# A change to a kernel

A Trainium2 kernel in Tile. Each change is traced through the code before it is run; then its result is given, and at the end why.

## The inputs

From the reference program:

~~~python
D_MODEL = 1024
BATCH = 1
SEQ = 2048
DEPTH = 1
DEC_BATCH = 8
DEC_SEQ = 1
PAST_LEN = 2048
PAGE_SIZE = 128
D_A = 512
HD_A = 64
H_A = D_A // HD_A
KV_A = 2
G_A = H_A // KV_A
WINDOW = 128
N_BUCKETS = 32
MAX_DIST = 128
D_B = 512
H_B = 8
DH_B = D_B // H_B
CHUNK_B = 128
D_C = 512
H_C = 4
DK_TOT = D_C // 2
DK_C = DK_TOT // H_C
DV_C = D_C // H_C
GLA_RANK = 16
GLA_TAU = 16.0
GLA_CHUNK = 64
D_MIX = D_A + D_B + D_C
EPS = 1e-6
NEG = -1e30
SPLITS = [D_A, KV_A * HD_A, KV_A * HD_A, D_A,
          D_B, D_B, D_B,
          DK_TOT, DK_TOT, D_C, D_C, GLA_RANK]
D_IN = sum(SPLITS)
kernel_name = "hymba_swa_gmlp_gla_step"
_first_inputs = setup_inputs
_narrow_inputs = setup_inputs
~~~

The reference program's inputs, by name, type and shape:

~~~text
x_prompt: float32 [1, 2048, 1024]
x_sample: float32 [8, 1, 1024]
state_swa_k: float32 [1, 8, 128, 2, 64]
state_swa_v: float32 [1, 8, 128, 2, 64]
state_gla: float32 [1, 8, 4, 64, 128]
rel_bias: float32 [32, 8]
norm_g: float32 [1, 1024]
w_in: float32 [1, 1024, 4368]
sinks: float32 [1, 8]
spatial_w: float32 [1, 8, 128, 128]
spatial_b: float32 [1, 8, 128]
chunk_ln_g: float32 [1, 512]
chunk_ln_b: float32 [1, 512]
gla_w_up: float32 [1, 16, 256]
gla_b_up: float32 [1, 256]
gla_norm_g: float32 [1, 512]
w_out: float32 [1, 1536, 1024]
final_norm_g: float32 [1024]
~~~

## The kernel

This version passes the check below. Parts that the changes do not touch are left out, as marked.

~~~python
import bisect
import math
from contextlib import ExitStack
import concourse.bass as bass
import concourse.tile as tile
from concourse import mybir
from concourse._compat import with_exitstack
from concourse.masks import make_identity
F32 = mybir.dt.float32
F16 = mybir.dt.float16
BF16 = mybir.dt.bfloat16
I32 = mybir.dt.int32
U32 = mybir.dt.uint32
AF = mybir.ActivationFunctionType
ALU = mybir.AluOpType
AX = mybir.AxisListType
PSUM = bass.MemoryType.PSUM
DRAM = bass.MemoryType.DRAM
SEQ = 2048
NB = 8
DM = 1024
DMIX = 1536
EPS = 1e-6
NCH = 8
CT = SEQ // NCH
NTILE = SEQ // 128
QS = 2.0 ** -15
PBIAS = 14.0 * math.log(2.0)
ETAB = 384
OFF = {}
# ... lines 31 to 35 left out
DIN = _o
@with_exitstack
def hybrid_step_kernel(ctx: ExitStack, tc: tile.TileContext, I, O):
    nc = tc.nc
    V, S, G, PE, SP = nc.vector, nc.scalar, nc.gpsimd, nc.tensor, nc.sync
    cst = ctx.enter_context(tc.tile_pool(name="cst", bufs=1))
    sm = ctx.enter_context(tc.tile_pool(name="sm", bufs=4))
    hp_ = ctx.enter_context(tc.tile_pool(name="hT", bufs=8))
    sl_ = ctx.enter_context(tc.tile_pool(name="slot", bufs=4))
    one = ctx.enter_context(tc.tile_pool(name="one", bufs=1))
    wk = ctx.enter_context(tc.tile_pool(name="wk", bufs=2))
    psp = ctx.enter_context(tc.tile_pool(name="psp", bufs=4, space=PSUM))
    psm = ctx.enter_context(tc.tile_pool(name="psm", bufs=4, space=PSUM))
    dr = ctx.enter_context(tc.tile_pool(name="dr", bufs=1, space=DRAM))
    cnt = [0]
    ONE = ("sinkc", "selc", "sw0", "sla", "slx", "sqd", "ski", "spr")
    TWO = ()
    VTB = 7
    FLD = 2.0
    MA0, MAD, MAS, MAP = 17, 6.5, 2.5, 21
    HT0, HTD, HTL = 22, 11, 18
    WB = {"pha": 1, "phb": 1, "yy": 6}
    def nm(s):
        cnt[0] += 1
        return f"{s}_{cnt[0]}"
    def small(shape, dt=F32, tag=None):
        w = 1
        for d in shape[1:]:
            w *= d
        return sm.tile(shape, dt, tag=tag or f"sm{w}", name=nm("sm"), bufs=1 if tag in ONE else 2 if tag in TWO else 8 if w <= 16 else 4)
    def pbank():
        return psp.tile([128, 512], F32, tag="pp", name=nm("pp"))
    def mbank():
        return psm.tile([128, 512], F32, tag="mx", name=nm("mx"))
    def hbuf(shape, dt):
        return hp_.tile(shape, dt, tag="hT", name=nm("hb"))
    def slot(shape, dt):
        return sl_.tile(shape, dt, tag="slot", name=nm("sl"))
    def w4(tag, shape, dt=F32):
        return wk.tile(shape, dt, tag=tag, name=nm(tag), bufs=WB.get(tag, 2))
    y_d = dr.tile([SEQ + NB, DMIX], F32, name="y_d")
    e_d = dr.tile([8, ETAB], F32, name="e_d")
    hs_d = dr.tile([16, DM], F16, name="hs_d")
    ys_d = dr.tile([16, DMIX], F16, name="ys_d")
    sp_d = dr.tile([NB, DIN], F32, name="sp_d")
    w_in = I["w_in"][0]
    w_out = I["w_out"][0]
    xp = I["x_prompt"][0]
    xs = I["x_sample"].rearrange("b t d -> (b t) d")
    ident = cst.tile([128, 128], F32, name="ident")
    ones = cst.tile([128, 128], F32, name="ones")
    upm = cst.tile([128, 128], F32, name="upm")
    gcol = cst.tile([128, 8], F32, name="gcol")
    gmax2 = cst.tile([128, 1], F32, name="gmax2")
    sinkb = cst.tile([128, 8], F32, name="sinkb")
    hs = cst.tile([128, 8, 32], F16, name="hs")
    selg = cst.tile([128, 8], F32, name="selg")
    LR = cst.tile([128, NTILE, 16], F32, name="LR")
    invs = cst.tile([128, 16], F32, name="invs")
    scal = cst.tile([128, 16], F32, name="scal")
    bup = cst.tile([128, 2], F32, name="bup")
    CHB = {1: 10, 2: 3, 4: 4}
    def chain(p, n):
        t = sm.tile([p, 8 * n], F32, tag=f"ch{n}", name=nm("ch"), bufs=CHB[n])
        return [t[:, i * n:(i + 1) * n] for i in range(8)]
    def rsqrt(ch, n):
        v, vh, y, b = ch[0], ch[1], ch[2], ch[3]
        V.tensor_scalar(out=vh, in0=v, scalar1=-0.5, scalar2=None, op0=ALU.mult)
        V.tensor_scalar(out=y.bitcast(I32), in0=v.bitcast(I32), scalar1=1, scalar2=None, op0=ALU.logical_shift_right)
        V.tensor_scalar(out=y.bitcast(I32), in0=y.bitcast(I32), scalar1=-1.0, scalar2=float(0x5F3759DF),
                        op0=ALU.mult, op1=ALU.add)
# ... lines 107 to 114 left out
    def pow2_scale(ch, base_inv, s_out, inv_out):
        T, e = ch[0].bitcast(I32), ch[1].bitcast(I32)
        V.tensor_scalar(out=e, in0=T, scalar1=24, scalar2=None, op0=ALU.logical_shift_right)
        si, ii = ch[2].bitcast(I32), ch[3].bitcast(I32)
        V.tensor_scalar(out=si, in0=e, scalar1=-1.0, scalar2=205.0, op0=ALU.mult, op1=ALU.add)
        V.tensor_scalar(out=ii, in0=e, scalar1=1.0, scalar2=float(base_inv), op0=ALU.mult, op1=ALU.add)
        V.tensor_scalar(out=s_out.bitcast(I32), in0=si, scalar1=23, scalar2=None, op0=ALU.logical_shift_left)
        V.tensor_scalar(out=inv_out.bitcast(I32), in0=ii, scalar1=23, scalar2=None, op0=ALU.logical_shift_left)
    SL = {}
    LOADP = {}
    INVI = {}
    def prep_slice(name, idx, cols, stage, dst, nload=1):
        n = sum(w for _, w in cols)
        inv = invs[:, idx:idx + 1]
        INVI[name] = inv
        st = {}
        def load_part(a, b):
            if "sg" not in st:
                st["sg"] = stage()
            for ap, k0, k1 in st["sg"]:
                lo, hi = max(a, k0), min(b, k1)
                c = 0
                for off, w in cols:
                    if lo < hi:
                        SP.dma_start(out=ap[:, lo - k0:hi - k0, c:c + w],
                                     in_=w_in[lo * 128:hi * 128, off:off + w].rearrange("(k p) n -> p k n", p=128))
                    c += w
        def load():
            for a in range(0, 8, 2):
                load_part(a, a + 2)
        def sq():
            st["dst"] = dst()
            SL[name] = st["dst"]
            acc = small([128, 4])
            for ap, k0, k1 in st["sg"]:
                for k in range(k0, k1, 2):
                    jk = st["dst"][:, 0, k:k + 2, :].bitcast(BF16)
                    S.activation(out=jk, in_=ap[:, k - k0:k - k0 + 2], func=AF.Square, accum_out=acc[:, k // 2:k // 2 + 1])
            st["acc"] = acc
        def sq2():
            acc = st["acc"]
            ps = mbank()
            tc.keep_in_program_order(PE.matmul(ps[:, 0:4], ones, acc, start=True, stop=True))
            ch = chain(128, 1)
            V.tensor_reduce(out=ch[5], in_=ps[:, 0:4], axis=AX.X, op=ALU.add)
            V.tensor_scalar(out=ch[0], in0=ch[5], scalar1=gmax2, scalar2=2e-20, op0=ALU.mult, op1=ALU.max)
            s = ch[4]
            pow2_scale(ch, 39, s, inv)
            gs = sm.tile([128, 8], F32, tag="gs", name=nm("gs"), bufs=3)
            V.tensor_scalar(out=gs, in0=gcol, scalar1=s, scalar2=None, op0=ALU.mult)
            st["gs"] = gs
        def split(a, b):
            def f():
                for ap, k0, k1 in st["sg"]:
                    for k in range(max(a, k0), min(b, k1)):
                        src = ap[:, k - k0, :]
                        hi = st["dst"][:, 0, k, :]
                        lo = st["dst"][:, 1, k, :]
                        gk = st["gs"][:, k:k + 1]
                        S.activation(out=hi, in_=src, func=AF.Copy, scale=gk)
                        V.scalar_tensor_tensor(out=lo, in0=src, scalar=gk, in1=hi, op0=ALU.mult, op1=ALU.subtract)
            return f
        LOADP[name] = [(lambda a=a: load_part(a, a + 2)) for a in range(0, 8, 2)]
        return [load, sq, sq2, split(0, 4), split(4, 8)]
    def stage_h(n):
        def f():
            return [(hbuf([128, 4, n], F32), 0, 4), (hbuf([128, 4, n], F32), 4, 8)]
        return f
    def stage_slot(n):
        def f():
            return [(slot([128, 8, n], F32), 0, 8)]
        return f
    def dst_slot(n):
        return lambda: slot([128, 2, 8, n], F16)
    def dst_one(n):
        return lambda: one.tile([128, 2, 8, n], F16, tag="s1", name=nm("s1"))
    hT = {}
    xst = {}
    def h_alloc(c):
        hT[c] = hbuf([128, 2, 8, CT], F16)
    def x_bufs(j):
        if not xst:
            xst[0], xst[1] = slot([128, 4096], F32), slot([128, 4096], F32)
        b = xst[j // 2][:, (j % 2) * 2048:(j % 2 + 1) * 2048]
        return b[:, 0:DM], b[:, DM:2 * DM].bitcast(F16).rearrange("p (a b) -> p a b", a=2)
    def x_load(t):
        xt, _ = x_bufs(t % 4)
        SP.dma_start(out=xt, in_=xp[t * 128:(t + 1) * 128, :])
    def norm_split(xt, xh, p):
        ch = chain(p, 1)
        S.activation(out=xh[:, 0, :].bitcast(BF16), in_=xt, func=AF.Square, accum_out=ch[4])
        q = 2.0 ** -20
        V.tensor_scalar(out=ch[0], in0=ch[4], scalar1=q / DM, scalar2=q * EPS, op0=ALU.mult, op1=ALU.add)
        rs = rsqrt(ch, 1)
        S.activation(out=xh[:, 0, :], in_=xt, func=AF.Copy, scale=rs)
        V.scalar_tensor_tensor(out=xh[:, 1, :], in0=xt, scalar=rs, in1=xh[:, 0, :], op0=ALU.mult, op1=ALU.subtract)
    def h_tile(t):
        c, j = divmod(t, 2)
        if j == 0:
            h_alloc(c)
        xt, xh = x_bufs(t % 4)
        norm_split(xt, xh, 128)
        for hl in range(2):
            SP.dma_start_transpose(out=hT[c][:, hl, :, j * 128:(j + 1) * 128], in_=xh[:, hl, :])
    def hs_prep():
        xt, xh = x_bufs(0)
        xt, xh = xt[:NB], xh[:NB]
        SP.dma_start(out=xt, in_=xs)
        norm_split(xt, xh, NB)
        for hl in range(2):
            SP.dma_start(out=hs_d[hl * 8:(hl + 1) * 8, :], in_=xh[:, hl, :])
        h16 = sm.tile([128, 8, 16], F16, tag="h16", name="h16", bufs=1)
        SP.dma_start_transpose(out=h16, in_=hs_d)
        G.memset(hs, 0.0)
        G.tensor_copy(out=hs[:, :, 0:16], in_=h16)
        V.tensor_reduce(out=selg, in_=ident.rearrange("p (g c) -> p c g", c=8), axis=AX.X, op=ALU.add)
    now = [0.0]
    EV = []
    def at(t, *fs):
        for f in fs:
            cnt[0] += 1
            bisect.insort(EV, (t, cnt[0], f))
    def tick(cols):
        now[0] += cols / 2400.0
        while EV and EV[0][0] <= now[0]:
            EV.pop(0)[2]()
    COST = {"unit_va": 24 * 144, "unit_k": 24 * CT, "unit_q": 24 * CT, "unit_qkc": 24 * CT, "unit_f": 36 * 512}
    PASSES = ((0, 0), (0, 1), (1, 0))
    def mm_col(name, c0, m, c):
        ps = pbank()
        w, h = SL[name], hT[c]
        n = 0
        for k in range(8):
            for wl, hl in PASSES:
                PE.matmul(ps[:m, :CT], w[:, wl, k, c0:c0 + m], h[:, hl, k, :], start=(n == 0), stop=(n == 23))
                n += 1
            tick(3 * CT)
        return ps
    def mm_tok(name, c0, n_, c, j):
        ps = pbank()
        w, h = SL[name], hT[c]
        n = 0
        for k in range(8):
            for hl, wl in PASSES:
                PE.matmul(ps[:, :n_], h[:, hl, k, j * 128:(j + 1) * 128], w[:, wl, k, c0:c0 + n_],
                          start=(n == 0), stop=(n == 23))
                n += 1
            tick(3 * n_)
        return ps
    scolA = cst.tile([128, 4, 8], F32, name="scolA")
    scolC = cst.tile([128, 4, 8], F32, name="scolC")
    slr = cst.tile([16, 8], F32, name="slr")
    def four_way(ps, n, lhs, ws):
        for i, w in enumerate(ws):
            g = 32 * (i % 4)
            PE.matmul(ps[g:g + 32, :n], lhs(i), w, start=(i < 4), stop=(i >= len(ws) - 4))
    def sample_proj(name, n, outs, keep=None):
        w = SL[name]
        inv = INVI[name]
        m = n % 128
        ps = mbank()
        four_way(ps, min(n, 512), lambda i: hs[:, i // 2, :], [w[:, i % 2, i // 2, 0:n] for i in range(16)])
        part = w4("yy", [128, 512])
        S.activation(out=part[:, :n], in_=ps[:, :n], func=AF.Copy, scale=inv)
        if keep is not None or m:
            p2 = mbank()
            cols = range(n // 128) if keep is not None else ()
            for ct in cols:
                PE.matmul(p2[:, ct * 8:ct * 8 + 8], part[:, ct * 128:(ct + 1) * 128], selg, start=True, stop=True)
            if keep is not None:
                V.tensor_copy(out=keep.rearrange("p a b -> p (a b)"), in_=p2[:, 0:32])
            if m:
                PE.matmul(p2[:m, 32:40], part[:, n - m:n], selg, start=True, stop=True)
                V.tensor_copy(out=slr, in_=p2[:m, 32:40])
        if outs:
            p3 = mbank()
            nf = n - m
            PE.matmul(p3[:8, :nf], selg, part[:, :nf], start=True, stop=True)
            row = w4("yy", [8, 512])
            S.copy(row[:, :nf], p3[:8, :nf])
            for a, b, off in outs:
                SP.dma_start(out=sp_d[:, off:off + b - a], in_=row[:, a:b])
    BM = {}
    def startup_consts():
        G.memset(ones, 1.0)
        make_identity(nc, ident)
        SP.dma_start(out=gcol, in_=I["norm_g"][0].rearrange("(k p) -> p k", p=128))
        gm = small([128, 1])
        V.tensor_reduce(out=gm, in_=gcol, axis=AX.X, op=ALU.max, apply_absolute_value=True)
        ps = mbank()
        PE.matmul(ps[:1, 0:128], gm, ident, start=True, stop=True)
        m1 = small([1, 1])
        V.tensor_reduce(out=m1, in_=ps[:1, 0:128], axis=AX.X, op=ALU.max)
        ps2 = mbank()
        PE.matmul(ps2[:, 0:1], ones[0:1, :], m1, start=True, stop=True)
        g1 = small([128, 1])
        V.tensor_copy(out=g1, in_=ps2[:, 0:1])
        V.scalar_tensor_tensor(out=gmax2, in0=g1, scalar=2.0, in1=g1, op0=ALU.mult, op1=ALU.mult)
    lc = {}
    def lc_load():
        SP.dma_start(out=upm, in_=I["c_up"])
        SP.dma_start(out=sinkb, in_=bass.AP(tensor=I["sinks"].tensor, offset=0, ap=[[0, 128], [1, 8]]))
        SP.dma_start(out=bup, in_=I["gla_b_up"][0].rearrange("(k p) -> p k", p=128))
        relx = sm.tile([33, 8], F32, tag="relx", name="relx", bufs=1)
        G.memset(relx, 1.0)
        SP.dma_start(out=relx[0:32, :], in_=I["rel_bias"])
        oh = w4("yy", [33, ETAB])
        SP.dma_start(out=oh, in_=I["c_oh"])
        lc["fl"] = small([128, 128])
        SP.dma_start(out=lc["fl"], in_=I["c_flip"])
        lc["relx"], lc["oh"] = relx, oh
    def lc_bias():
        ps = mbank()
        PE.matmul(ps[:8, :ETAB], lc["relx"], lc["oh"], start=True, stop=True)
        et = w4("yy", [8, ETAB])
        V.tensor_copy(out=et, in_=ps[:8, :ETAB])
        SP.dma_start(out=e_d, in_=et)
        BM["t"] = one.tile([128, 8, 256], F32, tag="bm", name="BM")
        for half in range(2):
            lc[half] = w4("Lp", [128, 4, 256])
            SP.dma_start(out=lc[half], in_=bass.AP(tensor=e_d.tensor, offset=half * 4 * ETAB,
                                                   ap=[[1, 128], [ETAB, 4], [1, 256]]))
    def lc_bm(half):
        def f():
            for q in range(2):
                ps = mbank()
                PE.matmul(ps, lc["fl"], lc[half][:, 2 * q:2 * q + 2, :].rearrange("p a b -> p (a b)"),
                          start=True, stop=True)
                V.tensor_scalar(out=BM["t"][:, half * 4 + 2 * q:half * 4 + 2 * q + 2, :].rearrange("p a b -> p (a b)"),
                                in0=ps, scalar1=rS, scalar2=-3e38, op0=ALU.mult, op1=ALU.max)
        return f
# ... lines 346 to 353 left out
    def consts_A0():
        V.tensor_scalar(out=cS, in0=INVI["A0"], scalar1=INVI["A1"], scalar2=0.125 / (QS * QS), op0=ALU.mult, op1=ALU.mult)
        V.reciprocal(out=rS, in_=cS)
    def consts_A():
        V.tensor_scalar(out=hgA, in0=INVI["A2"], scalar1=0.5, scalar2=None, op0=ALU.mult)
        V.tensor_scalar(out=cA, in0=hgA, scalar1=INVI["A1"], scalar2=1.0 / QS, op0=ALU.mult, op1=ALU.mult)
    Qt, Kt, Vt, Gt = {}, {}, {}, {}
    def unit_k(c):
        def f():
# ... lines 363 to 376 left out
            if c == NCH - 1:
                kf = small([128, 128])
                V.tensor_scalar(out=kf, in0=ps[:, CT - 128:CT], scalar1=INVI["A1"], scalar2=None, op0=ALU.mult)
                p2 = mbank()
                PE.transpose(p2[:, 0:128], kf, ident)
                ko = small([128, 128])
                S.copy(ko, p2[:, 0:128])
                SP.dma_start(out=O["swa_k_prompt"][0, 0].rearrange("s k d -> s (k d)"), in_=ko)
        return f
    def unit_va(c, j):
        def f():
            t = 2 * c + j
            ps = mm_tok("A1", 128, 144, c, j)
            vt = sm.tile([128, 2, 2, 64], F16, tag="vt", name=nm("vt"), bufs=VTB)
# ... lines 391 to 393 left out
            V.scalar_tensor_tensor(out=vt[:, :, 1, :], in0=pv, scalar=QS, in1=vt[:, :, 0, :],
                                   op0=ALU.mult, op1=ALU.subtract)
            V.tensor_scalar(out=LR[:, t, :], in0=ps[:, 128:144], scalar1=INVI["A1"], scalar2=None, op0=ALU.mult)
            if t == NTILE - 1:
                vo = small([128, 128])
                V.tensor_scalar(out=vo, in0=ps[:, 0:128], scalar1=INVI["A1"], scalar2=None, op0=ALU.mult)
                SP.dma_start(out=O["swa_v_prompt"][0, 0].rearrange("s k d -> s (k d)"), in_=vo)
        return f
    def unit_q(c, i):
        def f():
            ps = mm_col("A0", i * 128, 128, c)
            if i == 0:
                Qt[c] = w4("qk", [128, 4, 2, CT], F16)
            qt = Qt[c]
            for par in range(2):
                src = ps[par * 64:par * 64 + 64, :CT]
                own = slice(par * 64, par * 64 + 64)
                oth = slice(64 - par * 64, 128 - par * 64)
                S.activation(out=qt[own, i, par, :], in_=src, func=AF.Copy, scale=QS)
                V.scalar_tensor_tensor(out=qt[oth, i, par, :], in0=src, scalar=QS, in1=qt[own, i, par, :],
                                       op0=ALU.mult, op1=ALU.subtract)
        return f
    def unit_gate(name, hg, c, j):
        def f():
            ps = mm_tok(name, 0, 512, c, j)
            g = w4("yy", [128, 512])
            Gt[2 * c + j] = g
            S.activation(out=g, in_=ps, func=AF.Tanh, scale=hg)
            V.scalar_tensor_tensor(out=g, in0=g, scalar=1.0, in1=ps, op0=ALU.add, op1=ALU.mult)
        return f
    ast = {}
    def a_scores(n, hb):
        def f():
            c, j = divmod(n, 2)
            W = 256 if n else 128
            ko = j * 128 + (256 - W)
            L = w4("Lp", [128, 4, W])
            mx = small([128, 4])
            ast[n, hb] = {"L": L, "mx": mx}
            for pr in range(2):
                ps = mbank()
                pv = ps[:, :2 * W].rearrange("p (a b) -> p a b", a=2)
                for hh in range(2):
# ... lines 437 to 446 left out
    def a_soft(n, hb):
        def f():
            L = ast[n, hb]["L"]
            sk = sinkb[:, 4 * hb:4 * hb + 4]
            m2 = small([128, 4])
            V.tensor_tensor(out=m2, in0=ast[n, hb]["mx"], in1=sk, op=ALU.max)
            nb = small([128, 4])
            V.tensor_scalar(out=nb, in0=m2, scalar1=-1.0, scalar2=PBIAS, op0=ALU.mult, op1=ALU.add)
            sd = small([128, 4])
            V.tensor_tensor(out=sd, in0=sk, in1=nb, op=ALU.add)
            den = small([128, 4])
            es = small([128, 4])
            S.activation(out=es, in_=sd, func=AF.Exp)
            ast[n, hb]["nb"] = nb
            ast[n, hb]["den"] = den
            ast[n, hb]["es"] = es
        return f
    def a_exp(n, hb, q):
        def f():
            st = ast[n, hb]
            L, nb, den = st["L"], st["nb"], st["den"]
            for i in (2 * q, 2 * q + 1):
                S.activation(out=L[:, i, :], in_=L[:, i, :], func=AF.Exp, bias=nb[:, i:i + 1],
                             accum_out=den[:, i:i + 1])
        return f
    def a_split(n, hb):
        def f():
            st = ast[n, hb]
            L = st["L"]
            W = 256 if n else 128
            P = [w4("pha", [128, 4, W], F16), w4("phb", [128, 4, W], F16)]
            S.copy(P[0], L)
            G.tensor_tensor(out=P[1], in0=L, in1=P[0], op=ALU.subtract)
            den2 = small([128, 4])
            V.tensor_tensor(out=den2, in0=st["den"], in1=st["es"], op=ALU.add)
            if hb == 0:
                rc = sm.tile([128, 8], F32, tag="rc", name=nm("rc"), bufs=3)
# ... lines 484 to 486 left out
            V.reciprocal(out=r, in_=den2)
            V.tensor_scalar(out=rc[:, 4 * hb:4 * hb + 4], in0=r, scalar1=cA, scalar2=None, op0=ALU.mult)
            nt = 4 * (W // 128)
            PT = w4("pt", [128, 2, nt, 128], F16)
# ... lines 491 to 494 left out
    def a_pv(n, hb):
        def f():
            c, j = divmod(n, 2)
            ns = 2 if n else 1
            ps = mbank()
            PT = ast[n, hb]["PT"]
            for hh in range(4):
# ... lines 502 to 508 left out
            if hb == 0:
                ast[n, "y"] = w4("yy", [128, 8, 64])
            y = ast[n, "y"][:, 4 * hb:4 * hb + 4, :]
            V.tensor_tensor(out=y, in0=ps[:, 0:256].rearrange("p (a b) -> p a b", a=4),
                            in1=ast[n, "rc"][:, 4 * hb:4 * hb + 4].unsqueeze(2).to_broadcast([128, 4, 64]), op=ALU.mult)
            V.tensor_tensor(out=y, in0=y, in1=Gt[n][:, hb * 256:hb * 256 + 256].rearrange("p (a b) -> p a b", a=4),
                            op=ALU.mult)
            if hb == 1:
                SP.dma_start(out=y_d[n * 128:(n + 1) * 128, 0:512], in_=ast[n, "y"].rearrange("p a b -> p (a b)"))
        return f
    wsT = {}
    def consts_B():
        t = one.tile([128, 2048], F32, tag="bm", name="phB")
        wsT["w"] = t[:, 0:1024].rearrange("p (a b) -> p a b", a=8)
        wsT["g"] = t[:, 1024:1536]
        wsT["b"] = t[:, 1536:2048]
        wsT["bs"] = sm.tile([128, 8], F32, tag="bs", name="bs", bufs=1)
        ws = [w4("pha", [128, 4, 128]), w4("phb", [128, 4, 128])]
        for q in range(2):
            SP.dma_start(out=ws[q], in_=I["spatial_w"][0, 4 * q:4 * q + 4].rearrange("h i j -> i h j"))
        SP.dma_start(out=wsT["g"], in_=I["chunk_ln_g"].partition_broadcast(128).rearrange("p a b -> p (a b)"))
        SP.dma_start(out=wsT["b"], in_=I["chunk_ln_b"].partition_broadcast(128).rearrange("p a b -> p (a b)"))
        bsr = small([8, 128])
        SP.dma_start(out=bsr, in_=I["spatial_b"][0])
        for q in range(2):
            ps = mbank()
            for i in range(4):
                PE.transpose(ps[:, i * 128:(i + 1) * 128], ws[q][:, i, :], ident)
            V.tensor_tensor(out=wsT["w"][:, 4 * q:4 * q + 4, :], in0=ps.rearrange("p (a b) -> p a b", a=4),
                            in1=upm.unsqueeze(1).to_broadcast([128, 4, 128]), op=ALU.mult)
        ps = mbank()
        PE.transpose(ps[:, 0:8], bsr, ident[:8, :8])
        V.tensor_copy(out=wsT["bs"], in_=ps[:, 0:8])
    vf = {}
    def unit_vb(c, j):
        def f():
            ps = mm_tok("B0", 0, 512, c, j)
            if j == 0:
                vf[c] = w4("kk", [128, 2, 512])
            S.activation(out=vf[c][:, j, :], in_=ps, func=AF.Copy, scale=INVI["B0"])
        return f
    def unit_ub(c, j):
        def f():
            ps = mm_tok("B2", 0, 512, c, j)
            g = Gt[2 * c + j]
            V.tensor_tensor(out=g, in0=ps, in1=g, op=ALU.mult)
        return f
    def ln_stats(src, p, nt):
        mv = small([p, nt, 2])
        for j in range(nt):
            st6 = small([p, 6])
            V.bn_stats(out=st6, in_=src[:, j, :])
            V.bn_aggr(out=mv[:, j, :], in_=st6)
        ch = chain(p, nt)
        V.tensor_scalar(out=ch[0], in0=mv[:, :, 1], scalar1=EPS, scalar2=None, op0=ALU.add)
        r = rsqrt(ch, nt)
        nmr = ch[4]
        V.scalar_tensor_tensor(out=nmr, in0=mv[:, :, 0], scalar=-1.0, in1=r, op0=ALU.mult, op1=ALU.mult)
        return r, nmr
    def b_ln(c):
        def f():
            r, nmr = ln_stats(vf[c], 128, 2)
            for j in range(2):
                S.activation(out=vf[c][:, j, :], in_=vf[c][:, j, :], func=AF.Identity, scale=r[:, j:j + 1],
                             bias=nmr[:, j:j + 1])
        return f
    def b_aff(c):
        def f():
            for j in range(2):
                V.tensor_tensor(out=vf[c][:, j, :], in0=vf[c][:, j, :], in1=wsT["g"], op=ALU.mult)
                V.tensor_tensor(out=vf[c][:, j, :], in0=vf[c][:, j, :], in1=wsT["b"], op=ALU.add)
        return f
    yB = {}
    def b_mix(c, hb):
        def f():
            if hb == 0:
                yB[c] = w4("Lp", [128, 2, 512])
            ps = mbank()
            pv = ps.rearrange("p (a b) -> p a b", a=4)
            for i in range(4):
                h = 4 * hb + i
                PE.matmul(pv[:, i, :], wsT["w"][:, h, :], vf[c][:, :, h * 64:(h + 1) * 64], start=True, stop=True)
            t = w4("yy", [128, 4, 128])
            V.tensor_tensor(out=t, in0=pv, in1=wsT["bs"][:, 4 * hb:4 * hb + 4].unsqueeze(2).to_broadcast([128, 4, 128]),
                            op=ALU.add)
            for j in range(2):
# ... lines 595 to 601 left out
    def mixB(c):
        return [[b_ln(c)], [b_aff(c)], [], [b_mix(c, 0)], [b_mix(c, 1)]]
    gl = {}
    bh = {}
    Bm = cst.tile([128, 2, 16], F32, name="Bm")
    Bl = cst.tile([128, 2, 16], F32, name="Bl")
    Fs = cst.tile([128, 2, 16], F32, name="Fs")
    c0 = {}
    wup = []
    def load_wup():
        for hp in range(2):
            t = sm.tile([16, 128], F32, tag="vt", name=nm("wup"), bufs=VTB)
            SP.dma_start(out=t, in_=I["gla_w_up"][0, :, hp * 128:(hp + 1) * 128])
            wup.append(t)
        w3 = w4("yy", [16, 3, 256], BF16)
        r = w4("yy", [16, 256])
        for hp in range(2):
            cs = slice(hp * 128, hp * 128 + 128)
            V.tensor_copy(out=w3[:, 0, cs], in_=wup[hp])
            V.tensor_tensor(out=r[:, cs], in0=wup[hp], in1=w3[:, 0, cs], op=ALU.subtract)
        V.tensor_copy(out=w3[:, 1, :], in_=r)
        V.tensor_tensor(out=w3[:, 2, :], in0=r, in1=w3[:, 1, :], op=ALU.subtract)
        wst = sm.tile([96, 256], BF16, tag="vt", name="wst", bufs=VTB)
# ... lines 625 to 627 left out
        idb = sm.tile([128, 128], BF16, tag="vt", name="idb", bufs=VTB)
        gl["idb"] = idb
        V.tensor_copy(out=idb, in_=ident)
    def c0_up(g):
        def f():
# ... lines 633 to 637 left out
            c0[g] = w4("qk", [128, 2, 512])
            l6 = w4("yy", [128, 4, 96], BF16)
            src = LR[:, 4 * g:4 * g + 4, :]
            r = small([128, 4, 16])
# ... lines 642 to 657 left out
    def c0_exp(g):
        def f():
            for hp in range(2):
                S.activation(out=c0[g][:, hp, :], in_=bh[g][hp], func=AF.Abs)
            S.activation(out=c0[g], in_=c0[g], func=AF.Exp, scale=-1.0)
        return f
    def c0_ln(gs):
        def f():
            for g in gs:
                S.activation(out=c0[g], in_=c0[g], func=AF.Ln, bias=1.0)
        return f
# ... lines 669 to 683 left out
    def alloc_C():
        s1f = one.tile([128, 2176], F32, tag="s1", name="s1c")
        gl["att"] = [s1f[:, i * 512:(i + 1) * 512].rearrange("p (a b) -> p a b", a=4) for i in range(2)]
        gl["b3"] = s1f[:, 1024:2048].rearrange("p (a b) -> p a b", a=2)
        for i in range(2):
            G.memset(gl["att"][i], 0.0)
    def consts_C():
        t = one.tile([128, 2048], F32, tag="bm", name="phC")
        gl["gn"] = t[:, 0:512]
        SP.dma_start(out=gl["gn"], in_=I["gla_norm_g"].partition_broadcast(128).rearrange("p a b -> p (a b)"))
        gl["Sh"] = t[:, 512:768].rearrange("p (a b) -> p a b", a=2)
        gl["Z"] = t[:, 768:1024].rearrange("p (a b) -> p a b", a=2)
        V.tensor_tensor(out=Fs, in0=Bl, in1=Bm, op=ALU.subtract)
        V.tensor_tensor(out=Fs[:, :, 0:15], in0=Fs[:, :, 0:15], in1=Bm[:, :, 1:16], op=ALU.add)
        S.activation(out=Fs, in_=Fs, func=AF.Exp, scale=1.0 / 16.0)
        V.tensor_scalar(out=cq, in0=INVI["C0"], scalar1=0.125, scalar2=None, op0=ALU.mult)
    Et, QKc, vC = {}, {}, {}
    def c_exp(c):
        def f():
            e = w4("kk", [128, 2, 2, CT])
            Et[c] = e
            g, j = divmod(c, 2)
            for hp in range(2):
                src = bh[g][hp][:, j * CT:(j + 1) * CT]
                S.activation(out=e[:, 0, hp], in_=src, func=AF.Exp, scale=1.0 / 16.0)
                S.activation(out=e[:, 1, hp], in_=src, func=AF.Exp, scale=-1.0 / 16.0)
        return f
    def unit_qkc(c, w, hp):
        def f():
            ps = mm_col("C0", w * 256 + hp * 128, 128, c)
            if w == 0 and hp == 0:
                QKc[c] = w4("qk", [128, 2, 2, CT])
            V.scalar_tensor_tensor(out=QKc[c][:, w, hp, :], in0=ps[:, :CT], scalar=cq if w == 0 else INVI["C0"],
                                   in1=Et[c][:, w, hp, :], op0=ALU.mult, op1=ALU.mult)
        return f
    def unit_vc(c, j):
        def f():
            ps = mm_tok("C1", 0, 512, c, j)
            if j == 0:
                vC[c] = w4("Lp", [128, 2, 512])
            S.activation(out=vC[c][:, j, :], in_=ps, func=AF.Copy, scale=INVI["C1"])
        return f
    def unit_gc(c, j):
        base = unit_gate("C2", hgC, c, j)
        def f():
            base()
            V.tensor_tensor(out=Gt[2 * c + j], in0=Gt[2 * c + j], in1=gl["gn"], op=ALU.mult)
        return f
    def c_kT(c):
        def f():
            kt = w4("yy", [128, 2, 256])
            gl["kT"] = [kt[:, 0, :], kt[:, 1, :]]
            for j in range(2):
                ps = mbank()
                for hp in range(2):
                    PE.transpose(ps[:, hp * 128:(hp + 1) * 128], QKc[c][:, 1, hp, j * 128:(j + 1) * 128], ident)
                S.copy(gl["kT"][j], ps[:, 0:256])
        return f
    def c_att(c, j):
        def f():
            sl = slice(j * 128, (j + 1) * 128)
            att = gl["att"][j]
            for par in range(2):
                rows = slice(par * 64, par * 64 + 64)
                ps = mbank()
                pv = ps[:, 0:256].rearrange("p (a b) -> p a b", a=2)
                for hp in range(2):
                    PE.matmul(pv[:, hp, :], QKc[c][rows, 1, hp, sl], QKc[c][rows, 0, hp, sl], start=True, stop=True)
                V.copy_predicated(out=att.rearrange("p (a b) c -> p b a c", b=2)[:, par],
                                  mask=upm.bitcast(U32).unsqueeze(1).to_broadcast([128, 2, 128]), data=pv)
# ... lines 754 to 812 left out
    def mixC(c):
        return [[c_kT(c)], [c_att(c, 0)], [c_out(c, 0)], [c_norm(c, 0), c_att(c, 1)], [c_out(c, 1)], [c_norm(c, 1)]]
    wo = {}
    wos = cst.tile([128, 2], F32, name="wos")
    fin = {}
    def wo_sum(i):
        def f():
            st = slot([128, 4, DM], F32)
            SP.dma_start(out=st, in_=w_out[i * 512:(i + 1) * 512, :].rearrange("(k p) n -> p k n", p=128))
            if i == 0:
                fin["acc"] = sm.tile([128, 3], F32, tag="woacc", name="woacc", bufs=1)
# ... lines 824 to 832 left out
    def wo_load(i):
        def f():
            st = slot([128, 4, DM], F32)
            fin["st", i] = st
            SP.dma_start(out=st, in_=w_out[i * 512:(i + 1) * 512, :].rearrange("(k p) n -> p k n", p=128))
        return f
    def wo_split(i, q):
        def f():
            st = fin["st", i]
            w = hbuf([128, 2, 2, DM], F16)
            wo[2 * i + q] = w
            src = st[:, 2 * q:2 * q + 2, :]
            S.activation(out=w[:, 0], in_=src, func=AF.Copy, scale=wos[:, 0:1])
            V.scalar_tensor_tensor(out=w[:, 1], in0=src, scalar=wos[:, 0:1], in1=w[:, 0], op0=ALU.mult, op1=ALU.subtract)
        return f
    def fin_consts():
        fin["g"] = w4("Lp", [128, DM])
        SP.dma_start(out=fin["g"], in_=I["final_norm_g"].partition_broadcast(128))
    FT = {}
    def f_load(t):
        def f():
            F = slot([128, 4096], F32)
            FT[t] = {"y": F[:, 0:1536], "x": F[:, 1536:2560],
                     "h": F[:, 2560:4096].bitcast(F16).rearrange("p (a b) -> p a b", a=2)}
            SP.dma_start(out=FT[t]["y"], in_=y_d[t * 128:(t + 1) * 128, :])
            SP.dma_start(out=FT[t]["x"], in_=xp[t * 128:(t + 1) * 128, :])
        return f
    def y_split(d, p, inv_out):
        ch = chain(p, 1)
        S.activation(out=d["h"][:, 0, :].bitcast(BF16), in_=d["y"], func=AF.Square, accum_out=ch[4])
        V.tensor_scalar(out=ch[0], in0=ch[4], scalar1=2.0, scalar2=2e-30, op0=ALU.mult, op1=ALU.max)
        s, iv = ch[5], ch[6]
        pow2_scale(ch, 49, s, iv)
        V.tensor_tensor(out=inv_out, in0=iv, in1=wos[:p, 1:2], op=ALU.mult)
        S.activation(out=d["h"][:, 0, :], in_=d["y"], func=AF.Copy, scale=s)
        V.scalar_tensor_tensor(out=d["h"][:, 1, :], in0=d["y"], scalar=s, in1=d["h"][:, 0, :],
                               op0=ALU.mult, op1=ALU.subtract)
    def f_prep(t):
        def f():
            d = FT[t]
            d["inv"] = sm.tile([128, 1], F32, tag="finv", name=nm("finv"), bufs=4)
            y_split(d, 128, d["inv"])
            yT = hbuf([128, 2, 12, 128], F16)
            d["yT"] = yT
            for hl in range(2):
                SP.dma_start_transpose(out=yT[:, hl], in_=d["h"][:, hl, :])
        return f
    def final_norm(xo, out, junk, p):
        ch = chain(p, 1)
        S.activation(out=junk, in_=xo, func=AF.Square, accum_out=ch[4])
        V.tensor_scalar(out=ch[0], in0=ch[4], scalar1=1.0 / DM, scalar2=EPS, op0=ALU.mult, op1=ALU.add)
        r = rsqrt(ch, 1)
        V.scalar_tensor_tensor(out=junk, in0=xo, scalar=r, in1=fin["g"][:p], op0=ALU.mult, op1=ALU.mult)
        SP.dma_start(out=out, in_=junk)
# ... lines 887 to 918 left out
    sa = {}
    def sA_load():
        kp, vp = w4("pt", [128, 8, 128]), w4("pt", [128, 8, 128])
        sa["K"], sa["V"] = kp, vp
        for t, nm_, off in ((kp, "state_swa_k", OFF["ka"]), (vp, "state_swa_v", OFF["va"])):
            SP.dma_start(out=t, in_=I[nm_][0].rearrange("t s k d -> s t (k d)"))
            SP.dma_start(out=t[0:1], in_=sp_d[:, off:off + 128].unsqueeze(0))
        for nm_, o_, off in (("state_swa_k", "swa_k_sample", OFF["ka"]), ("state_swa_v", "swa_v_sample", OFF["va"])):
# ... lines 927 to 932 left out
        SP.dma_start(out=bs, in_=bass.AP(tensor=e_d.tensor, offset=127, ap=[[0, 8], [ETAB, 8], [1, 128]]))
        SP.dma_start(out=bs[:, 0:1], in_=bass.AP(tensor=e_d.tensor, offset=255, ap=[[0, 8], [ETAB, 8], [1, 1]]))
        sk = small([64, 1], tag="sinkc")
        sa["sink"] = sk
        SP.dma_start(out=sk, in_=bass.AP(tensor=I["sinks"].tensor, offset=0, ap=[[0, 8], [1, 8], [1, 1]]))
        gg = small([64, 64])
        sa["g"] = gg
        SP.dma_start(out=gg, in_=bass.AP(tensor=sp_d.tensor, offset=OFF["ga"], ap=[[DIN, 8], [64, 8], [1, 64]]))
        sel = small([64, 2], tag="selc")
        sa["sel"] = sel
        SP.dma_start(out=sel, in_=I["c_sel"])
    def sA_kT():
        kt = [w4("pha", [128, 4, 128]), w4("phb", [128, 4, 128])]
        sa["KT"] = kt
# ... lines 947 to 960 left out
    def sA_soft():
# ... lines 962 to 965 left out
        L = small([64, 128])
        V.scalar_tensor_tensor(out=L, in0=ps[:64, 0:128], scalar=0.125, in1=sa["bias"], op0=ALU.mult, op1=ALU.add)
        mx = small([64, 1])
        V.tensor_reduce(out=mx, in_=L, axis=AX.X, op=ALU.max)
        m2 = small([64, 1])
        V.tensor_tensor(out=m2, in0=mx, in1=sa["sink"], op=ALU.max)
        nb = small([64, 1])
        V.tensor_scalar(out=nb, in0=m2, scalar1=-1.0, scalar2=None, op0=ALU.mult)
        den, es = small([64, 1]), small([64, 1])
        S.activation(out=L, in_=L, func=AF.Exp, bias=nb, accum_out=den)
        S.activation(out=es, in_=sa["sink"], func=AF.Exp, bias=nb)
        d2, r = small([64, 1]), small([64, 1])
        V.tensor_tensor(out=d2, in0=den, in1=es, op=ALU.add)
        V.reciprocal(out=r, in_=d2)
        P = small([64, 128])
        V.tensor_scalar(out=P, in0=L, scalar1=r, scalar2=None, op0=ALU.mult)
# ... lines 982 to 986 left out
        V.tensor_copy(out=pad.rearrange("p (t c) -> p t c", c=72)[:, :, 0:8],
                      in_=ps[:, 0:64].rearrange("p (t c) -> p t c", c=8))
# ... lines 989 to 992 left out
        V.tensor_scalar(out=o1, in0=ps2[:64, 0:64], scalar1=sa["sel"][:, 0:1], scalar2=None, op0=ALU.mult)
        V.scalar_tensor_tensor(out=o2, in0=ps2[:64, 64:128], scalar=sa["sel"][:, 1:2], in1=o1, op0=ALU.mult, op1=ALU.add)
        th = small([64, 64])
        S.activation(out=th, in_=sa["g"], func=AF.Tanh, scale=0.5)
        V.scalar_tensor_tensor(out=th, in0=th, scalar=1.0, in1=sa["g"], op0=ALU.add, op1=ALU.mult)
        y = small([64, 64])
        V.scalar_tensor_tensor(out=y, in0=o2, scalar=0.5, in1=th, op0=ALU.mult, op1=ALU.mult)
        SP.dma_start(out=bass.AP(tensor=y_d.tensor, offset=SEQ * DMIX, ap=[[DMIX, 8], [64, 8], [1, 64]]), in_=y)
# ... lines 1001 to 1003 left out
        SP.dma_start(out=rows[:, 0, :], in_=sp_d[:, OFF["vb"]:OFF["vb"] + 512])
        SP.dma_start(out=rows[:, 1, :], in_=sp_d[:, OFF["ub"]:OFF["ub"] + 512])
        SP.dma_start(out=g, in_=sp_d[:, OFF["gb"]:OFF["gb"] + 512])
        w0 = small([8, 2, 8], tag="sw0")
        SP.dma_start(out=w0[:, 0, :], in_=bass.AP(tensor=I["spatial_w"].tensor, offset=0, ap=[[0, 8], [128 * 128, 8], [1, 1]]))
        SP.dma_start(out=w0[:, 1, :], in_=bass.AP(tensor=I["spatial_b"].tensor, offset=0, ap=[[0, 8], [128, 8], [1, 1]]))
        v = rows[:, 0, :]
        r, nmr = ln_stats(rows[:, 0:1, :], 8, 1)
        S.activation(out=v, in_=v, func=AF.Identity, scale=r, bias=nmr)
        V.tensor_tensor(out=v, in0=v, in1=wsT["g"][:8], op=ALU.mult)
# ... lines 1014 to 1028 left out
    def sC_la():
        ea = cst.tile([128, 2, 8], F32, name="sea")
# ... lines 1031 to 1041 left out
    def sC_ln():
        S.activation(out=sc["l"], in_=sc["l"], func=AF.Ln, bias=1.0)
    def sC_exp():
        l, xx, ea = sc["l"], sc["x"], sc["ea"]
        V.scalar_tensor_tensor(out=l, in0=xx, scalar=0.0, in1=l, op0=ALU.min, op1=ALU.subtract)
        S.activation(out=ea, in_=l, func=AF.Exp, scale=1.0 / 16.0)
        ei = cst.tile([128, 2, 8], F32, name="sei")
        S.activation(out=ei, in_=l, func=AF.Exp, scale=-1.0 / 16.0)
        sc["ei"] = ei
    def sC_load():
        sc["S"], sc["v"] = hbuf([128, 8, 2, 128], F32), hbuf([128, 8, 2, 128], F32)
        for e in range(2):
# ... lines 1054 to 1106 left out
    def sC_state():
        k = scolC[:, 2:4, :]
        for hp in range(2):
            eb = sc["ea"][:, hp, :].unsqueeze(2).to_broadcast([128, 8, 128])
            kb = k[:, hp, :].unsqueeze(2).to_broadcast([128, 8, 128])
            V.tensor_tensor(out=sc["S"][:, :, hp, :], in0=sc["S"][:, :, hp, :], in1=eb, op=ALU.mult)
            V.tensor_tensor(out=sc["v"][:, :, hp, :], in0=sc["v"][:, :, hp, :], in1=kb, op=ALU.mult)
            V.tensor_tensor(out=sc["S"][:, :, hp, :], in0=sc["S"][:, :, hp, :], in1=sc["v"][:, :, hp, :], op=ALU.add)
        for e in range(2):
            for a in range(2):
                SP.dma_start(out=O["gla_state_sample"][0, :, 2 * a + e].rearrange("t d v -> d t v"),
                             in_=sc["S"][e * 64:e * 64 + 64, :, a, :])
    def sF_prep():
        F = slot([128, 4096], F32)
# ... lines 1121 to 1125 left out
        d["inv"] = sm.tile([NB, 1], F32, tag="sfinv", name="sfinv", bufs=1)
# ... lines 1127 to 1129 left out
        yT = sm.tile([128, 12, 16], F16, tag="ysT", name="ysT", bufs=1)
        SP.dma_start_transpose(out=yT, in_=ys_d)
        d["yT"] = sm.tile([128, 12, 32], F16, tag="ysP", name="ysP", bufs=1)
# ... lines 1133 to 1148 left out
    def weave(units, side):
        total = sum(COST.get(u.__qualname__.split(".")[2], 24 * 512) for u in units) / 2400.0
        for i, fs in enumerate(side):
            at(now[0] + (i + 1) * total / len(side) - 1e-3, *fs)
        for u in units:
            u()
    def merge(*seqs):
        n = max((len(s) for s in seqs), default=0)
        out = [[] for _ in range(n)]
        for s in seqs:
            for i, fs in enumerate(s):
                out[i * n // len(s)] += fs
        return out
    def spread(steps, at, total):
        out = [[] for _ in range(total)]
        for s, i in zip(steps, at):
            out[min(i, total - 1)].append(s)
        return out
    if True:
# ... lines 1168 to 1195 left out
        def hp_steps(c):
            if c >= NCH:
                return []
            a, b = 2 * c, 2 * c + 1
            nx = [(lambda t=t: x_load(t)) for t in (a + 4, b + 4) if t < NTILE]
            return [[lambda: h_tile(a)], nx[:1], [], [lambda: h_tile(b)], nx[1:]]
        def unitsA(c):
            return [unit_va(c, 0), unit_va(c, 1), unit_k(c)] + [unit_q(c, i) for i in range(4)]
        def gatesA(c):
            return [unit_gate("A2", hgA, c, 0), unit_gate("A2", hgA, c, 1)]
        TQ, TG, TC = 15.68, 20.48, 25.92
        tg = [TQ * 2 + 5.12 * (n + 1) for n in range(4)]
        for n in range(4, NTILE):
            tg.append(2 * TQ + TG + TC * (n // 2 - 2) + TQ + 5.12 * (n % 2 + 1))
        TB = tg[-1]
        for m in range(32):
# ... lines 1212 to 1240 left out
        at(ts, lambda: sample_proj("A1", 272, [(0, 256, OFF["ka"])]))
        at(ts + 8, lambda: sample_proj("A0", 512, [], keep=scolA))
        at(ts + 16, lambda: sample_proj("A2", 512, [(0, 512, OFF["ga"])]))
        at(TB - 3, prB[2][0])
        for u in unitsA(0) + unitsA(1) + gatesA(0) + gatesA(1):
            u()
        for c in range(2, NCH):
            for u in unitsA(c) + gatesA(c):
                u()
        for c in range(NCH):
            units = [unit_vb(c, 0), unit_vb(c, 1), unit_gate("B1", hgB, c, 0), unit_gate("B1", hgB, c, 1),
                     unit_ub(c, 0), unit_ub(c, 1)]
            extra = []
            if c == 0:
                for f, d in zip(prB[2][1:], (0, 9, 10.5, 12)):
                    at(now[0] + d, f)
                V.tensor_scalar(out=hgB, in0=INVI["B1"], scalar1=0.5, scalar2=None, op0=ALU.mult)
                side = [[]] * 11 + [[lambda: V.tensor_scalar(out=cB, in0=hgB, scalar1=INVI["B2"], scalar2=None, op0=ALU.mult),
                                     consts_B]]
            else:
                side = mixB(c - 1)
            if c == 1:
                extra = spread([sA_load, sA_kT], [1, 4], 6)
            if c == 2:
                extra = spread([sA_soft, sA_pv,
                                lambda: sample_proj("B0", 512, [(0, 512, OFF["vb"])]),
                                lambda: sample_proj("B1", 512, [(0, 512, OFF["gb"])]),
                                lambda: sample_proj("B2", 512, [(0, 512, OFF["ub"])])], [0, 2, 3, 4, 5], 6)
            if c == 3:
                extra = spread([sB], [2], 6)
            if c == 4:
                extra = spread([load_wup, alloc_C, c0_up(0), c0_up(1), c0_exp(0), c0_exp(1), c0_ln((0, 1)), c0_scan(0), c0_scan(1)],
                               [0, 0, 0, 1, 2, 3, 4, 5, 5], 6)
            if c == 5:
                extra = spread([c0_up(2), c0_up(3), c0_exp(2), c0_exp(3), sC_la, c0_ln((2, 3)), sC_ln, c0_scan(2),
                                c0_scan(3), sC_exp],
                               [0, 1, 2, 2, 3, 4, 4, 5, 5, 5], 6)
            if c == 6:
                extra = spread([prC[0][0]], [3], 6)
            if c == 7:
                extra = spread(prC[0][1:] + [prC[1][0]], [1, 2, 3, 4, 4], 6)
            weave(units, merge(side, extra) or [[]])
        for c in range(NCH):
            if c == 0:
# ... lines 1285 to 1289 left out
            units = [unit_qkc(c, 0, 0), unit_qkc(c, 0, 1), unit_qkc(c, 1, 0), unit_qkc(c, 1, 1),
                     unit_vc(c, 0), unit_vc(c, 1), unit_gc(c, 0), unit_gc(c, 1)]
            side = []
            extra = []
            if c == 0:
                def hgc():
                    V.tensor_scalar(out=hgC, in0=INVI["C2"], scalar1=0.5, scalar2=None, op0=ALU.mult)
                extra = spread(prC[1][1:] + prC[2][0:3] + [hgc] + prC[2][3:], [0, 0, 0, 1, 1, 3, 3, 3, 4, 4], 8)
            else:
                side = mixC(c - 1)
            if c + 1 < NCH:
                extra = merge(extra, spread([c_exp(c + 1)], [7], 8))
            if c == 1:
                extra = merge(extra, spread([
                    lambda: sample_proj("C0", 512, [], keep=scolC),
                    lambda: sample_proj("C1", 512, [(0, 512, OFF["vc"])]),
                    lambda: sample_proj("C2", 512, [(0, 512, OFF["gc"])])], [1, 4, 6], 8))
            if c == 2:
                extra = merge(extra, spread([sC_load], [0], 8))
            if c == 3:
                extra = merge(extra, spread([sC_mix, sC_state], [0, 2], 8))
            if c in (1, 2, 3):
                extra = merge(extra, spread([wo_sum(c - 1)], [3], 8))
            if c in (4, 5, 6):
                i = c - 4
                extra = merge(extra, spread([wo_load(i), wo_split(i, 0), wo_split(i, 1)], [0, 5, 6], 8))
            if c == 7:
                extra = merge(extra, spread([f_load(0), f_prep(0), f_load(1)], [0, 3, 6], 8))
            weave(units, merge(side, extra) or [[]])
        side = mixC(NCH - 1)
        fin_consts()
        for t in range(NTILE):
            if t + 1 < NTILE and t:
                f_prep(t + 1)()
            if t + 2 < NTILE:
                at(now[0] + FLD, f_load(t + 2))
            ex = []
            if t == 0:
# ... lines 1328 to 1330 left out
            if t == 4:
                ex = [[sF_unit]]
            weave([unit_f(t, 0), unit_f(t, 1)], ex or [[]])
_INS = ['x_prompt', 'x_sample', 'state_swa_k', 'state_swa_v', 'state_gla', 'rel_bias', 'norm_g', 'w_in', 'sinks',
        'spatial_w', 'spatial_b', 'chunk_ln_g', 'chunk_ln_b', 'gla_w_up', 'gla_b_up', 'gla_norm_g', 'w_out',
        'final_norm_g']
_OUTS = [('y_prompt', (1, 2048, 1024)), ('y_sample', (8, 1, 1024)), ('swa_k_prompt', (1, 1, 128, 2, 64)),
# ... lines 1338 to 1360 left out
def kernel(**inputs):
# ... lines 1362 to 1368 left out
    for name, a in src.items():
        arrays[f"in_{name}_dram"] = a
        I[name] = nc.dram_tensor(f"in_{name}_dram", a.shape, mybir.dt.from_np(a.dtype), kind="ExternalInput").ap()
    for i, (name, shape) in enumerate(_OUTS):
        O[name] = nc.dram_tensor(f"out_{i}_dram", shape, F32, kind="ExternalOutput").ap()
# ... lines 1374 to 1378 left out
~~~

## The check

Each version is built for the chip and then run in the instruction-level simulator with its race detector on. The run must end, and the outputs must be finite and agree with the reference within bounds. A version can fail by a data race, a semaphore race, a deadlock, NaN or inf, wrong values, a read of memory that it has not written, or a refusal by the build. The simulator fills memory that was never written with NaN and refuses most reads of bytes that still belong to an earlier tile. Tile gives a tile its slot at its first write; tiles of one tag take their slots in the order in which the code first writes them, while other ready work may be reordered; a deadlock over slots is found when the kernel is built.

## Change 1, to the kernel above

~~~diff
--- before.py
+++ after.py
@@ -78,6 +78,7 @@
     hs_d = dr.tile([16, DM], F16, name="hs_d")
     ys_d = dr.tile([16, DMIX], F16, name="ys_d")
     sp_d = dr.tile([NB, DIN], F32, name="sp_d")
+    sq_d = dr.tile([DIN // 16 + 8, 128 * 16], F32, name="sq_d")
     w_in = I["w_in"][0]
     w_out = I["w_out"][0]
     xp = I["x_prompt"][0]
@@ -276,24 +277,34 @@
         four_way(ps, min(n, 512), lambda i: hs[:, i // 2, :], [w[:, i % 2, i // 2, 0:n] for i in range(16)])
         part = w4("yy", [128, 512])
         S.activation(out=part[:, :n], in_=ps[:, :n], func=AF.Copy, scale=inv)
-        if keep is not None or m:
+        def columns():
             p2 = mbank()
             cols = range(n // 128) if keep is not None else ()
-            for ct in cols:
-                PE.matmul(p2[:, ct * 8:ct * 8 + 8], part[:, ct * 128:(ct + 1) * 128], selg, start=True, stop=True)
+            todo = [(p2[:, ct * 8:ct * 8 + 8], part[:, ct * 128:(ct + 1) * 128]) for ct in cols]
+            if m:
+                todo.append((p2[:m, 32:40], part[:, n - m:n]))
+            for o, a in todo:
+                tc.keep_in_program_order(PE.matmul(o, a, selg, start=True, stop=True))
             if keep is not None:
                 V.tensor_copy(out=keep.rearrange("p a b -> p (a b)"), in_=p2[:, 0:32])
             if m:
-                PE.matmul(p2[:m, 32:40], part[:, n - m:n], selg, start=True, stop=True)
                 V.tensor_copy(out=slr, in_=p2[:m, 32:40])
+        if keep is not None or m:
+            at(now[0] + 6, columns)
         if outs:
-            p3 = mbank()
-            nf = n - m
-            PE.matmul(p3[:8, :nf], selg, part[:, :nf], start=True, stop=True)
-            row = w4("yy", [8, 512])
-            S.copy(row[:, :nf], p3[:8, :nf])
-            for a, b, off in outs:
-                SP.dma_start(out=sp_d[:, off:off + b - a], in_=row[:, a:b])
+            (a, nf, off), = outs
+            nb = nf // 64
+            base = off * 128
+            SP.dma_start(out=bass.AP(tensor=sq_d.tensor, offset=base, ap=[[nf, 128], [1, nf]]), in_=part[:, :nf])
+            t = w4("yy", [8 * nb, 8, 64])
+            for g in range(4):
+                SP.dma_start(out=t[:, 2 * g:2 * g + 2, :],
+                             in_=bass.AP(tensor=sq_d.tensor, offset=base + 32 * g * nf, ap=[[64, 8 * nb], [8 * nf, 2], [1, 64]]))
+            red = small([8 * nb, 64])
+            def add():
+                V.tensor_reduce(out=red, in_=t.rearrange("p q j -> p j q"), axis=AX.X, op=ALU.add)
+                SP.dma_start(out=bass.AP(tensor=sp_d.tensor, offset=off, ap=[[DIN, 8], [64, nb], [1, 64]]), in_=red)
+            at(now[0] + 8, add)
     BM = {}
     def startup_consts():
         G.memset(ones, 1.0)
@@ -530,6 +541,9 @@
         SP.dma_start(out=wsT["b"], in_=I["chunk_ln_b"].partition_broadcast(128).rearrange("p a b -> p (a b)"))
         bsr = small([8, 128])
         SP.dma_start(out=bsr, in_=I["spatial_b"][0])
+        wsT["ws"], wsT["bsr"] = ws, bsr
+    def consts_B2():
+        ws, bsr = wsT["ws"], wsT["bsr"]
         for q in range(2):
             ps = mbank()
             for i in range(4):
@@ -1260,7 +1274,7 @@
             else:
                 side = mixB(c - 1)
             if c == 1:
-                extra = spread([sA_load, sA_kT], [1, 4], 6)
+                extra = spread([consts_B2, sA_load, sA_kT], [0, 1, 4], 6)
             if c == 2:
                 extra = spread([sA_soft, sA_pv,
                                 lambda: sample_proj("B0", 512, [(0, 512, OFF["vb"])]),
@@ -1305,7 +1319,7 @@
                     lambda: sample_proj("C1", 512, [(0, 512, OFF["vc"])]),
                     lambda: sample_proj("C2", 512, [(0, 512, OFF["gc"])])], [1, 4, 6], 8))
             if c == 2:
-                extra = merge(extra, spread([sC_load], [0], 8))
+                extra = merge(extra, spread([sC_load], [1], 8))
             if c == 3:
                 extra = merge(extra, spread([sC_mix, sC_state], [0, 2], 8))
             if c in (1, 2, 3):
~~~

### Trace

1. Hunks in order.
 - `sq_d`: a new DRAM tile [DIN // 16 + 8, 2048] in pool `dr`.
 - `sample_proj`: the selector matmuls move into `columns()`, queued 6 us later with `tc.keep_in_program_order`. The `p3`/`row` path becomes: `part` to `sq_d`, four DMAs back into `t` (tag `yy`), and a reduce into `red` (tag `sm64`) in `add()`, queued 8 us later, which then writes `sp_d`.
 - `consts_B` is cut; the transposes and `wsT["w"]`, `wsT["bs"]` go to `consts_B2` (tags `pha`, `phb`, `sm128`).
 - `consts_B2` goes in chunk 1 of B, step 0.
 - `sC_load` moves from step 0 to step 1 of chunk 2 of C.

2. Does `sq_d` hold every write? SPLITS sum to DIN = 512+128+128+512+1536+256+256+512+512+16 = 4368. Rows are 273+8 = 281, so 281·2048 = 575,488 elements. A write covers `off*128` to `(off+nf)*128`, at most 4368·128 = 559,104. It is in bounds, and distinct `off` ranges give disjoint regions.

3. Is the reshuffle correct? `four_way` puts weight i at PSUM rows 32·(i%4), and `hs[:, i // 2, :]` has 32 columns: 8 hi, 8 lo, 16 zeros from `G.memset(hs, 0.0)`. All 128 rows of `part[:, :nf]` are therefore written. `selg[p,c]` is 1 where p%8 == c, so the old result sums rows 8q+c.
 - New read, group g: address 32·g·nf + 64·r + 8·nf·q + j. With nf = 64·nb and r = c·nb + b, this is row 32g+8q+c, column 64b+j.
 - A1: nf=256, nb=4, 32 partitions; r=0 is c=0,b=0; r=5 is c=1,b=1; r=31 is c=7,b=3. For 512: nb=8, 64 partitions, r=63 is c=7,b=7.
 - q covers 0 and 1 only; rows 16 to 31 of each group are zero, so eight terms suffice. `t[:, 2 * g:2 * g + 2, :]` over g=0..3 fills all eight. The rearrange "p q j -> p j q" with axis X sums q.
 - Output `[[DIN, 8], [64, nb], [1, 64]]` takes row c·nb+b to sample c, column off+64b. The element counts match: 32·64 = 8·4·64 and 64·64 = 8·8·64. The arithmetic closes.

4. Are operands legal? `t` and `red` are F32 in SBUF on VectorE, and the DMAs touch only SBUF and DRAM. `(a, nf, off), = outs` unpacks one triple; every printed call with outs has exactly one, starting at 0. `t` takes 8·64·4 = 2048 bytes per partition, the same as `part`; `red` uses the existing 64-wide class, so no tag is added.

5. `columns`: for A1, keep is None and m = 272 % 128 = 16, so only `p2[:16, 32:40]` is written and read into `slr`. For A0 and C0, m = 0 and four matmuls fill columns 0 to 31, all of which are read. Several matmuls with `start=True` share the bank. The Trainium skill's PSUM page says a first matmul clears bits over the bank, not data; none of these accumulates afterwards, so the values stand.

6. Does each deferred write precede its reader in the code?
 - A: the last add comes about 24 us after `ts`; `sA_load` runs at chunk 1 of B, step 1, about 41 us past the start of B. The value of `ts` is in lines left out; the three calls use A weights and nothing printed puts them that late.
 - B: a chunk is 6·24·512/2400 = 30.72 us, six steps of 5.12. B0, B1, B2 run at 20.48, 25.6, 30.72 of chunk 2; adds at 28.48, 33.6, 38.72. The last is 8 us into chunk 3, while `sB` at step 2 runs at 15.36. Ordered.
 - C: a chunk is (4·24·256 + 4·24·512)/2400 = 30.72, eight steps of 3.84. C2 at step 6 is at 26.88, its add at 34.88, which is 4.16 into chunk 2. The old `sC_load` slot, 3.84, would precede it; step 1 is 7.68. Ticks there are 0.32 us, so rounding does not invert them. `sC_mix` is in chunk 3, later.
 - `slr` and `scolA`, `scolC` are read only by later stages (`sC_la` in chunk 5 of B, `sA_kT`, `sC_mix` and `sC_state`).

7. Can `yy`, six slots, jam? Tiles now held over time are `part` (up to 6 us where `columns` exists) and `t` (8 us).
 - B, chunk 2 at 25.6: gates of chunk 1 (two), gates of chunk 2 (two), `t` of B0, then `b_mix`'s `t`: six, equal to the pool. That mix frees the chunk 1 gates, and B1 follows it in the merged list: two gates, `t` of B0, `part`, `t` = five.
 - C, chunk 1: around step 1 there are `kT`, two gates and `part`: four. At step 4 the first norm precedes C1: `kT`, one gate, `part`, `t`: four. At step 6: one new gate, `t` of C1, `part`, `t` of C2: four. Temporaries in `c_out` and `c_norm` are left out.
 - A: the mix schedule is left out. If MA0, MAD and MAP mean start, period and PV delay, about three gates and one `y` are live; `part` and `t` make six. At ts+8, A1's `part` is already freed at ts+6, so the pair is `t` and the new `part`; at ts+16, A0's `part` went at ts+14.
 `add` waits on its own DMAs and on a `red` slot in `sm64`'s order of first writes, so `t` drains unless the work ahead in that order stalls. `columns` is pinned on TensorE, so `part` could close a cycle, but the count does not exceed six.

8. `sm64`, four slots: `red` takes its slot at the reduce. `gg` is held from chunk 1 to `sA_pv`; before it only A reduces, already finished, and B's come after. No cycle appears.

9. `consts_B2`: `consts_B` is the twelfth of twelve steps of chunk 0 and loads `ws`, `bsr`, `g`, `b`. `consts_B2` runs in step 0 of chunk 1, after `b_ln(0)`, which needs none of its output. `b_mix(0, 0)`, the first reader of `wsT["w"]` and `wsT["bs"]`, is at step 3. `sA_kT`, the next printed user of `pha`/`phb` (bufs=1), is at step 4, after the transposes. Closed by that order.

10. Could the DRAM round trip race? `part` to `sq_d` and back, and `red` to `sp_d`, run on one queue; the Trainium skill's DMA page says queue order does not order a read after a write. The order must come from Tile's tracking of accesses through `sq_d.tensor` and `sp_d.tensor`; `lc_bias` writes `e_d` and reads it through `bass.AP(tensor=e_d.tensor, ...)`, and the sampled `y_d` rows are written the same way. These accesses carry the tile's tensor, so dependencies and waits are generated.

11. Weighing: indices, bounds and reader order all close. The riskiest access is the `sp_d` write by C2's `add`, closed by `spread([sC_load], [1], 8)`. What remains is the `yy` count in A, whose schedule is partly unseen. The forecast is that the version passes, with a slot deadlock as the main alternative.

Verdict before the run: it passes the check (chance of passing: 77 in 100).

### Result

The version passed the check. It also gave the right result on a Trainium2 chip.

## Why change 1 passed

A near version produced NaN or inf:

~~~text
NonfiniteError: sp_d_85 has 4096 nan elements, 100%
~~~

From that version to this one:

~~~diff
--- before.py
+++ after.py
@@ -305,5 +305,5 @@
                 V.tensor_reduce(out=red, in_=t.rearrange("p q j -> p j q"), axis=AX.X, op=ALU.add)
                 SP.dma_start(out=bass.AP(tensor=sp_d.tensor, offset=off, ap=[[DIN, 8], [64, nb], [1, 64]]), in_=red)
-            at(now[0] + 10, add)
+            at(now[0] + 8, add)
     BM = {}
     def startup_consts():
@@ -1320,5 +1320,5 @@
                     lambda: sample_proj("C2", 512, [(0, 512, OFF["gc"])])], [1, 4, 6], 8))
             if c == 2:
-                extra = merge(extra, spread([sC_load], [0], 8))
+                extra = merge(extra, spread([sC_load], [1], 8))
             if c == 3:
                 extra = merge(extra, spread([sC_mix, sC_state], [0, 2], 8))
~~~

The weakest place was the deferred `add` of `C2`: its `sp_d` write must be issued in code before the read in `sC_load`, because a wait can only follow from a write the code has already made. `C2` runs at step 6 of chunk 1, 26.88 us in. With `at(now[0] + 8, add)` the write comes at 34.88, that is 4.16 into the 30.72 us chunk 2. `spread([sC_load], [1], 8)` reads at 7.68, after it.

The near version had `at(now[0] + 10, add)` and step 0: the write at 6.16 into chunk 2, the load at 3.84. Its message, `sp_d_85 has 4096 nan elements, 100%`, fits one 8 by 512 block not yet written when it was read. `C1`'s add, at 29.2 of chunk 1, already preceded the load, so the block is likely that of `gc`; the load's own lines are left out.

The step move is what decides: by the same arithmetic +8 with step 0 still reads first (3.84 against 4.16), and +10 with step 1 would write first (6.16 against 7.68); both not run. The rule comes from the code's order of issue and the message, NaN being what the simulator puts in unwritten memory.

The trace in hindsight. The forecast was right. Step 6 decided it: it compared 4.16 with 7.68 and said that the old slot, 3.84, "would precede it", which is the near version's failure. The order within A in step 6 rested on `ts`, and step 7's "about three gates" on left-out schedule lines; that `scolA` and `slr` are read only later was also unseen, the bodies of their readers being left out. The pass settles these for this program: no slot deadlock over `yy`, and no early read of `slr`, `scolA` or the A columns that reached a failure. Step 10's reliance on tracking through `sq_d.tensor` and `sp_d.tensor` also held: no race in the simulator, and the chip result was right.

To carry over. When a write to a DRAM tile is put off to a later event, work out that event's time and every reader's time on the same clock, across chunk boundaries, and check that the code issues the write first.
